# A change to a kernel

A Trainium2 kernel in raw Bass for eight cores. Each change is traced through the code before it is run; then its result is given, and at the end why.

## The inputs

From the reference program:

~~~python
D_MODEL = 1024
BATCH = 1
SEQ = 1024
DEPTH = 2
DEC_BATCH = 8
DEC_SEQ = 4
PAST_LEN = 512
PAGE_SIZE = 128
N_A_LAYERS = DEPTH // 2
N_B_LAYERS = DEPTH - N_A_LAYERS
SSM_GROUP = 16
SSM_GROUPS = D_MODEL // SSM_GROUP
SSM_STATE = 64
DT_MIN = 0.001
DT_MAX = 0.1
N_HEADS = 8
HEAD_DIM = D_MODEL // (2 * N_HEADS)
V_DIM = 2 * HEAD_DIM
Q_DIM = N_HEADS * 2 * HEAD_DIM
KV_DIM = Q_DIM + N_HEADS * V_DIM
D_FF = 4 * D_MODEL
NUM_BUCKETS = 32
MAX_DISTANCE = 128
Q_BLOCK = 128
N_MOD = 6
ALPHA = (2.0 * DEPTH) ** 0.25
BETA = (8.0 * DEPTH) ** -0.25
LN_EPS = 1e-5
NEG_INF = -1e30
kernel_name = "yoco_s5_diffattn_decoder_step"
~~~

The reference program's inputs, by name, type and shape, before any split over the cores:

~~~text
x_prompt: float32 [1, 1024, 1024]
x_sample: float32 [8, 4, 1024]
state_ssm_re: float32 [1, 8, 64, 64]
state_ssm_im: float32 [1, 8, 64, 64]
cache_k: float32 [40, 128, 8, 2, 64]
cache_v: float32 [40, 128, 8, 128]
page_table: int32 [8, 4]
c_prompt: float32 [1, 1024]
c_sample: float32 [8, 1024]
rel_bias: float32 [32, 8]
w_ada: float32 [2, 1024, 6144]
b_ada: float32 [2, 6144]
ln_g: float32 [2, 2, 1024]
ln_b: float32 [2, 2, 1024]
ssm_lam_re: float32 [1, 64, 64]
ssm_lam_im: float32 [1, 64, 64]
ssm_log_dt: float32 [1, 64]
ssm_b_re: float32 [1, 64, 64, 16]
ssm_b_im: float32 [1, 64, 64, 16]
ssm_c_re: float32 [1, 64, 16, 64]
ssm_c_im: float32 [1, 64, 16, 64]
ssm_d: float32 [1, 1024]
ssm_w_glu_a: float32 [1, 1024, 1024]
ssm_w_glu_b: float32 [1, 1024, 1024]
w_ada_kv: float32 [1024, 2048]
b_ada_kv: float32 [2048]
w_kv: float32 [1024, 2048]
attn_w_q: float32 [1, 1024, 1024]
attn_lam: float32 [1, 4, 64]
attn_subln_g: float32 [1, 128]
attn_w_o: float32 [1, 1024, 1024]
mlp_w1: float32 [2, 1024, 4096]
mlp_w2: float32 [2, 4096, 1024]
~~~

## The kernel

This version passes the check below. Parts that the changes do not touch are left out, as marked.

~~~python
import math
from contextlib import ExitStack, contextmanager
import numpy as np
import concourse.bass as bass
from concourse import mybir
F32 = mybir.dt.float32
F32R = mybir.dt.float32r
I32 = mybir.dt.int32
ALU = mybir.AluOpType
ACT = mybir.ActivationFunctionType
P = 128
D = 1024
KT = D // P
SEQ = 1024
NCORES = 8
NB, ST = 1, 4
NS = 8
NT = SEQ + NS
OWN = SEQ // NCORES
OT = OWN + NS
NCH = 3
CH = NT // NCH
LASTP = SEQ - 2 * CH
NC2 = 1 + NB
G, GC, NP = 64, 16, 64
GB = P // GC
L = 8
NCK = SEQ // L
H, HD, VD = 8, 64, 128
DFF = 4096
# ... lines 31 to 37 stand in the diff
LAM_INIT = 0.8 - 0.6 * math.exp(-0.3)
NMOD = 14
WC = 256
# ... lines 41 to 47 left out
NPT = EIS + 1
# ... lines 49 to 55 left out
    def turn(self, i, per_turn, before=0):
# ... lines 57 to 92 left out
def params_block(nc, a, m):
    MAG = 12582912.0
    with ExitStack() as c:
        sb = lambda n, s, d=F32: c.enter_context(nc.sbuf_tensor(n, s, d, side="right"))
# ... lines 97 to 101 left out
        rows = sb("prows", [G, NPT, P])
# ... lines 103 to 113 left out
        S = lambda n: signal(n)
# ... lines 115 to 119 left out
        turned, turned_out, silu_half, dve_chain, relx_set = S("p_turned"), S("p_turned_out"), S("p_silu"), S("p_dve"), S("p_relx")
# ... lines 121 to 136 left out
        for half, (x, y) in enumerate((("ssm_c_re", "ssm_c_im"), ("ssm_c_im", "ssm_c_re"))):
# ... lines 138 to 141 left out
        for half, (x, y) in enumerate((("state_ssm_re", "state_ssm_im"), ("state_ssm_im", "state_ssm_re"))):
# ... lines 143 to 147 left out
        def _(sp):
# ... lines 149 to 166 left out
        def _(pool):
# ... lines 168 to 177 left out
            wide = lambda j: m.modt[:, j * KT:(j + 1) * KT, 1:NC2].to_broadcast([P, KT, ST])
# ... lines 179 to 185 left out
        def _(act):
# ... lines 187 to 199 left out
            for t in range(2 * KT):
                act.activation(m.modt[:, t, :], m.ps[:, 7, t * NC2:(t + 1) * NC2], ACT.Identity,
                               bias=m.bat[:, t:t + 1]).then_inc(mod_added, 1)
# ... lines 203 to 405 left out
    layer, first = divmod(2 * D + n * WC, 6 * D)
    w = a["w_ada"][layer] if layer < 2 else a["w_ada_kv"]
    return w.rearrange("(k p) n -> p k n", p=P)[:, :, first:first + WC]
def ssm_block(nc, a, m):
    with ExitStack() as c:
        sb = lambda n, s, d=F32: c.enter_context(nc.sbuf_tensor(n, s, d, side="right"))
        signal = c.enter_context(semaphores(nc))
        S = lambda n: signal(n)
# ... lines 414 to 430 left out
        before = sb("before", [P, GB, NCK + 1])
# ... lines 432 to 557 left out
        def _(pe):
            pe.sem_inc(g_turned, 1)
            pe.sem_inc(y_done, 1)
            bank = lambda b, g: m.ps[:, b + g // 4, (g % 4) * P:(g % 4 + 1) * P]
# ... lines 562 to 629 left out
        def _(v):
# ... lines 631 to 653 left out
            def turn(i, s, last):
# ... lines 655 to 662 left out
                banks = lambda b: m.ps[:, b:b + 2, :].rearrange("p u (g c) -> p (u g) c", c=NCK)
# ... lines 664 to 708 left out
class Stream:
    def __init__(self, nc, c, name):
        sb = lambda n, d=F32: c.enter_context(nc.sbuf_tensor(f"{name}_{n}", [P, 2, KT * WC], d))
        self.raw, self.hi, self.lo = sb("wraw"), sb("whi", F32R), sb("wlo", F32R)
# ... lines 713 to 735 stand in the diff
        return tuple(x[:, n % 2].rearrange("p (k n) -> p k n", k=k) for x in (self.hi, self.lo))
def three_pass(pe, out, lhs, rhs, first, last):
# ... lines 738 to 740 left out
def chunk(n):
    return slice(n * CH, (n + 1) * CH)
def gated_add(v, ch, m, src, gate, tile, n, free, tmp):
# ... lines 744 to 749 left out
    v.scalar_tensor_tensor(xt[:, n * CH:n * CH + w], src[:, 0:w], gp, xt[:, n * CH:n * CH + w],
                           ALU.mult, ALU.add).then_inc(free, 1)
# ... lines 752 to 755 left out
class Norm:
# ... lines 757 to 761 left out
    def work(self, m, i):
# ... lines 763 to 775 left out
    def variance(self, pe, m, i):
# ... lines 777 to 779 left out
        work = self.work(m, i)
# ... lines 781 to 797 left out
    def modulate(self, act, m, i):
        act.wait_ge(self.scaled, i + 1)
        width = LASTP if i == NCH - 1 else CH
        work = self.work(m, i)
        for k in range(KT):
            q = act.activation(work[:, k, 0:width], m.x[:, k, i * CH:i * CH + width], ACT.Identity,
                               scale=m.cs[:, self.n, k, 0:1], bias=m.cb[:, self.n, k, 0:1])
        q.then_inc(self.h_ready, 1)
        act.wait_ge(self.h_ready, i + 1)
        if i == NCH - 1:
            act.wait_ge(self.samples_ready, 1)
        act.copy(m.hhi[:, :, chunk(i)], work).then_inc(self.hi_ready, 1)
# ... lines 810 to 821 left out
def modulations(v, ch, m):
    tt, ts = v.tensor_tensor, v.tensor_scalar
# ... lines 824 to 830 left out
def coefficients(v, ch, m):
    tt, ts = v.tensor_tensor, v.tensor_scalar
# ... lines 833 to 840 left out
    ts(m.lna[:, 0:24], m.lnt[:, 0:24], ALPHA, None, ALU.mult)
    ts(m.lna[:, 32:56], m.lnt[:, 32:56], ALPHA, None, ALU.mult)
# ... lines 843 to 849 stand in the diff
    ch(q)
# ... lines 851 to 861 stand in the diff
        S = lambda n: signal("f_" + n)
        tmp = c.enter_context(nc.sbuf_tensor("f_tmp", [P, NS], F32, side="right"))
        sig, prod = m.pair[:, 0:2], m.pair[:, 2:4]
        relu, sq = m.pair[:, 0:2], m.pair[:, 2:4]
        pair_done, sig_ready, pair_out, x_done, glu_sums = S("pair"), S("sig"), S("pair_out"), S("x_done"), S("glu_sums")
        up_done, down_done, relu_ready, bank_free, hid_hi, hid_lo, mlp_sums, gained = (
# ... lines 868 to 874 stand in the diff
        LATE = (NMOD - 2) * KT
        xrows = m.kt[:].rearrange("p h t -> p (h t)")[:, 0:SEQ // P * D].rearrange("p (t f) -> p t f", f=D)
        tiles = [(m.xsum[0:ST, 0:D], a["x_sample"].rearrange("b t f -> (b t) f"), SEQ, ST)]
# ... lines 878 to 887 left out
        HK, TURNS, UP, DOWN = 4, DFF // (4 * P), 4 * NCH, KT * NCH
# ... lines 889 to 894 left out
        KV0 = W1 + 4 * TURNS
        khi, klo = m.kk[:, 0], m.kk[:, 1]
# ... lines 897 to 908 stand in the diff
        def pieces(n):
            if n < W1:
                return glu_halves(a, st, n)
            if n < KV0:
                e, j = divmod(n - W1, 4)
                if j < 2:
                    parts, src = KT, w1[:, :, e * HK * P + j * WC:e * HK * P + (j + 1) * WC]
# ... lines 916 to 923 stand in the diff
            st.load(sp, 0, pieces(0))
            for t, (dst, src, _, _) in enumerate(tiles):
                sp.dma_start(dst, src).then_inc(row_in[t], 16)
                if t == 3:
# ... lines 928 to 946 stand in the diff
            def add_up(order, g, x_in, count, summed):
                t, n = order[g]
                pool.wait_ge(x_in, count)
                if t == 0:
                    pool.tensor_copy(m.xsum[:, chunk(n)], m.x[:, 0, chunk(n)]).then_inc(summed, 1)
                else:
                    pool.wait_ge(summed, order.index((t - 1, n)) + 1)
                    pool.tensor_tensor(m.xsum[:, chunk(n)], m.xsum[:, chunk(n)], m.x[:, t, chunk(n)], ALU.add).then_inc(summed, 1)
# ... lines 955 to 960 left out
            def hidden_low(e, first, last):
                for g in range(first, last):
                    f, n = ups[e][g]
                    pool.wait_ge(hid_hi, e * UP + g + 1)
                    pool.tensor_tensor(klo[:, f, chunk(n)], sq[:, g % 2], khi[:, f, chunk(n)].bitcast(F32),
                                       ALU.subtract).then_inc(hid_lo, 1)
# ... lines 967 to 979 left out
            for e in range(TURNS):
                if e > 0:
                    st.cut_lo(pool, W1 + 4 * e + 1)
                half = up_end(e, 0)
# ... lines 984 to 986 left out
                st.cut_lo(pool, W1 + 4 * e + 3)
                if e < LAST:
                    st.cut_lo(pool, W1 + 4 * e + 4)
# ... lines 990 to 997 stand in the diff
                act.wait_ge(pair_done, p + 1)
                if p >= 2:
                    act.wait_ge(pair_out, p - 1)
                act.activation(sig[:, p % 2], m.ps[:, 2 * (p % 3) + 1, 0:CH], ACT.Sigmoid).then_inc(sig_ready, 1)
            def squares(e, first, last):
                for g in range(first, last):
                    f, n = ups[e][g]
                    act.wait_ge(up_done, e * UP + g + 1)
                    act.activation(relu[:, g % 2], m.ps[:, g % 6, 0:CH], ACT.Relu).then_inc(relu_ready, 1)
                    act.wait_ge(bank_free, e * TURN + g + 1)
                    act.copy(khi[:, f, chunk(n)], sq[:, g % 2]).then_inc(hid_hi, 1)
            def keep_rows(first, last):
                for t in range(first, last):
                    _, _, start, n = tiles[t]
# ... lines 1012 to 1038 left out
            for e in range(TURNS):
                if e > 0:
                    st.cut_hi(act, W1 + 4 * e + 1, down_done, e * DOWN)
                half = up_end(e, 0)
# ... lines 1043 to 1054 left out
            st.cut_hi(act, KV0 + 1, down_done, TURNS * DOWN)
            norm1.modulate(act, m, 1)
# ... lines 1057 to 1066 stand in the diff
            def gate(p):
                t, n = pairs[p]
                v.wait_ge(sig_ready, p + 1)
                v.tensor_tensor(prod[:, p % 2], m.ps[:, 2 * (p % 3), 0:CH], sig[:, p % 2], ALU.mult).then_inc(pair_out, 1)
                v.wait_ge(pair_out, p + 1)
                gated_add(v, ch, m, prod[:, p % 2], 2, t, n, x_done, tmp[:])
            def hidden(e, first, last):
                for g in range(first, last):
                    v.wait_ge(relu_ready, e * UP + g + 1)
                    if e * UP + g >= 2:
                        v.wait_ge(hid_lo, e * UP + g - 1)
                    v.scalar_tensor_tensor(sq[:, g % 2], m.ps[:, g % 6, 0:CH], 0.0, relu[:, g % 2], ALU.max,
                                           ALU.mult).then_inc(bank_free, 1)
            def add(e, first, last):
                for g in range(first, last):
                    t, n = downs[e][g]
                    v.wait_ge(down_done, e * DOWN + g + 1)
                    gated_add(v, ch, m, m.ps[:, g % 6, 0:CH], 5, t, n, bank_free, tmp[:])
# ... lines 1085 to 1107 stand in the diff
            v.wait_ge(m.stored, 64)
            modulations(v, ch, m)
            v.sem_inc(mods_read, 1)
# ... lines 1111 to 1156 left out
            norm1.low_dve(v, m, 2)
            ch(v.tensor_copy(m.xo[:], m.x[:, :, NT - OT:NT]))
# ... lines 1159 to 1172 stand in the diff
            def glu_half(p, j):
                t, n = pairs[p]
# ... lines 1175 to 1179 left out
                hi, lo = halves(st.hi[:, t % 2]), halves(st.lo[:, t % 2])
# ... lines 1181 to 1188 left out
            def bank(e, g):
# ... lines 1190 to 1206 left out
            def down(e, first, last):
                for g in range(first, last):
# ... lines 1209 to 1212 left out
                    for k in range(HK):
                        if t == 0:
                            pe.wait_ge(hid_lo, e * UP + ups[e].index((k, n)) + 1)
# ... lines 1216 to 1218 left out
            def turn_keys(n, first):
                for h in range(H):
                    q = pe.transpose(m.ps[0:n, 6 + h // 4, (h % 4) * P:(h % 4 + 1) * P], m.kt[:, h, first:first + n], m.ident[:])
                q.then_inc(turned, 1)
# ... lines 1223 to 1239 stand in the diff
                        x = (m.hhi, m.hlo)
                        ends = k == 0, k == KT - 1
                        if what == "k":
                            q = three_pass(pe, m.ps[:, g % 6, 0:CH], [y[:, k, cols_] for y in w], [y[:, k, chunk(ck)] for y in x], *ends)
# ... lines 1244 to 1251 stand in the diff
                pe.wait_ge(row_in[t], 16)
                if t >= BEFORE - 1:
# ... lines 1254 to 1301 left out
            project(0, 1)
            norm1.mean(pe, m, 2, mlp_sums, 3 * KT)
# ... lines 1304 to 1311 stand in the diff
        signal = c.enter_context(semaphores(nc))
        S = lambda n: signal("t_" + n)
        KB = SEQ // P
# ... lines 1315 to 1328 left out
        bd, bias = sb("bd", [P, 2, SEQ]), sb("bias", [P, 2, SEQ])
        lg = [[sb(f"lg{s}{k}", [P, SEQ]) for k in range(2)] for s in range(2)]
        wt = sb("wt", [P, 2, KB, P])
        mx, nmx, sums, rec = sb("mx", [P, 2, 2]), sb("nmx", [P, 2, 2]), sb("sums", [P, 2, 2]), sb("rec", [P, 2, 2])
# ... lines 1333 to 1341 left out
        chain = S("dve")
        blk = c.enter_context(nc.Block())
        ck = a["cache_k"].rearrange("n p h c d -> (n p) (h c d)")
# ... lines 1345 to 1354 left out
        def _(sp):
# ... lines 1356 to 1371 left out
        def _(pool):
# ... lines 1373 to 1382 left out
        def _(act):
# ... lines 1384 to 1413 left out
        def _(pe):
# ... lines 1415 to 1435 left out
            flat = qbd[:].rearrange("p h x -> p (h x)")
# ... lines 1437 to 1500 left out
        def _(v):
            ch = Chain(v, chain)
            tt, ts, stt = v.tensor_tensor, v.tensor_scalar, v.scalar_tensor_tensor
# ... lines 1504 to 1519 left out
            for half in range(2):
                part = slice(half * HD, (half + 1) * HD)
# ... lines 1522 to 1526 left out
            def half_bias(h, u):
                s, half = h % 2, slice(u * 512, (u + 1) * 512)
# ... lines 1529 to 1550 left out
            for h in range(H):
# ... lines 1552 to 1564 left out
                if h == S_AT:
# ... lines 1566 to 1571 left out
                    ts(smax[:, 2:3], smax[:, 1:2], -1.0, None, ALU.mult).then_inc(s_soft, 1)
                if h == S_AT + 1:
                    v.wait_ge(s_exp, 1)
                    ch(v.reciprocal(ssum[:, 1:2], ssum[:, 0:1]))
                    ts(ls[:], ls[:], ssum[:, 1:2], rowlam[:, 0:1], ALU.mult, ALU.mult).then_inc(s_norm, 1)
# ... lines 1577 to 1581 left out
            v.tensor_copy(m.o[:, :, OWN:OWN + ST], m.ps[:, 6, 0:HS].rearrange("p (h t) -> p h t", t=ST)).then_inc(pv_out, 1)
            v.wait_ge(pv_out, 1)
def layer_block(nc, a, m):
    with ExitStack() as c:
# ... lines 1586 to 1604 stand in the diff
        slots = [(wo[:, :, n * WC:(n + 1) * WC], KT) for n in range(D // WC)]
        slots += [(w1[:, :, n * WC:(n + 1) * WC], KT) for n in range(DFF // WC)]
# ... lines 1607 to 1645 stand in the diff
            sp.dma_start(a["o_y_sample"].rearrange("b t f -> (b t) f"), srows[:]).then_inc(m.stored, 16)
# ... lines 1647 to 1681 stand in the diff
            tt, ts, stt = v.tensor_tensor, v.tensor_scalar, v.scalar_tensor_tensor
            ch(ts(gain[:], m.lnt[:, 64:65], 1.0 - LAM_INIT, None, ALU.mult))
            ch(v.tensor_copy(from_head[:], m.ident[0:H, 0:H].rearrange("h (j o) -> h j o", o=1).to_broadcast([H, H, P])))
            v.wait_ge(deviated, 1)
            v.reciprocal(hstd[:], hstd[:]).then_inc(inverse, 1)
            v.wait_ge(spread, 1)
# ... lines 1688 to 1760 stand in the diff
            v.tensor_copy(srows[:], m.ps[0:ST, 4:6, :].rearrange("p u q -> p (u q)")).then_inc(copied, 1)
        @blk.tensor
        def _(pe):
# ... lines 1764 to 1819 stand in the diff
                q = pe.transpose(m.ps[0:ST, 4 + k // 4, (k % 4) * P:(k % 4 + 1) * P], m.xo[:, k, OWN:OWN + ST], m.ident[:])
            q.then_inc(turned, 1)
class Mem:
    pass
def program(nc, a):
    with ExitStack() as c:
        sb = lambda n, s, d=F32: c.enter_context(nc.sbuf_tensor(n, s, d))
        m = Mem()
        m.stored = c.enter_context(nc.semaphore("outputs_stored"))
        m.ps = c.enter_context(nc.psum_tensor("ps", [P, 8, 512], F32))
        m.ident, m.ones = sb("ident", [P, P]), sb("ones", [P, P])
        m.eps = sb("eps", [P, 1])
        m.comb, m.valid = sb("comb", [2 * H * ST, H * ST]), sb("valid", [P, NCK])
        m.modt, m.bat = sb("modt", [P, NMOD * KT, NC2]), sb("bat", [P, NMOD * KT])
        m.lnt, m.lna = sb("lnt", [P, 65]), sb("lna", [P, 64])
        m.cs, m.cb = sb("cs", [P, 4, KT, NC2]), sb("cb", [P, 4, KT, NC2])
        with ExitStack() as held, ExitStack() as keys:
            with ExitStack() as ch:
                with ExitStack() as c1:
# ... lines 1839 to 1847 left out
                    with nc.sbuf_tensor("arows", [NC2, 2, D], F32, side="right") as m.arows:
                        with nc.sbuf_tensor("wada", [P, 2 * NSL, KT, WC], F32, side="right") as m.wada:
                            params_block(nc, a, m)
                    m.hhi, m.hlo = (ch.enter_context(nc.sbuf_tensor(n, [P, KT, NT], F32R)) for n in ("hhi", "hlo"))
# ... lines 1852 to 1858 stand in the diff
                m.x = xv[:, 0:KT * NT].rearrange("p (k t) -> p k t", t=NT)
                m.xsum = xv[:, KT * NT:(KT + 1) * NT]
                m.v = xv[:, 0:(SEQ // P + 1) * D].rearrange("p (t f) -> p t f", f=D)
                m.kk = sbh(keys, "kk", [P, 2, H // 2, NT], F32R)
                m.kt = nc.alloc_sbuf_tensor_at("kt", [P, H, NT], F32, offset=nc.sbuf_top)
# ... lines 1864 to 1867 left out
            m.wo0 = held.enter_context(nc.sbuf_tensor("wo0", [P, KT * WC], F32))
# ... lines 1869 to 1890 left out
    own.update(c_valid=valid, c_keymask=keymask)
    return {name + "_in": np.ascontiguousarray(x) for name, x in own.items()}
def kernel(**inputs):
# ... lines 1894 to 1910 left out
    for name, _ in _OUTS:
        parts = [x["out_" + name] for x in r]
# ... lines 1913 to 1917 left out
~~~

## The check

Each version is built for the chip and then run in the instruction-level simulator with its race detector on. The run must end, and the outputs must be finite and agree with the reference within bounds. A version can fail by a data race, a semaphore race, a deadlock, NaN or inf, wrong values, a read of memory that it has not written, or a refusal by the build. The simulator fills memory that was never written with NaN and refuses most reads of bytes that still belong to an earlier tile.

## Change 1, to the kernel above

~~~diff
--- before.py
+++ after.py
@@ -31,7 +31,8 @@
 PAGE = 128
 PAST = 512
 NPG = PAST // PAGE
-RING, CUTS = 6, 4
+RING = 12
+TW = OWN + ST
 ALPHA = (2.0 * 2) ** 0.25
 LN_EPS = 1e-5
 NEG = -1e30
@@ -713,23 +714,27 @@
         signal = c.enter_context(semaphores(nc))
         self.landed = [signal(f"{name}_landed0"), signal(f"{name}_landed1")]
         self.hi_ready, self.lo_ready = signal(f"{name}_hi_ready"), signal(f"{name}_lo_ready")
-    def load(self, sp, n, pieces):
+    def load(self, sp, n, pieces, free=None, count=None):
         if n >= 2:
-            sp.wait_ge(self.lo_ready, n - 1)
+            sp.wait_ge(free or self.lo_ready, count or n - 1)
         for dst, src in pieces:
             sp.dma_start(dst, src).then_inc(self.landed[n % 2], 16)
     def landed_by(self, n):
         glu = min(n, KT - 2 + n % 2)
         return 32 * (glu // 2 + 1) + 16 * (n // 2 - glu // 2)
-    def cut_hi(self, act, n, done=None, count=None):
-        act.wait_ge(self.landed[n % 2], self.landed_by(n))
+    def cut_hi(self, act, n, done=None, count=None, slot=None):
+        slot = n if slot is None else slot
+        act.wait_ge(self.landed[slot % 2], self.landed_by(slot))
         if done is not None:
             act.wait_ge(done, count)
-        act.copy(self.hi[:, n % 2], self.raw[:, n % 2]).then_inc(self.hi_ready, 1)
-    def cut_lo(self, pool, n):
+        act.copy(self.hi[:, n % 2], self.raw[:, slot % 2]).then_inc(self.hi_ready, 1)
+    def cut_lo(self, pool, n, slot=None):
+        slot = n if slot is None else slot
         pool.wait_ge(self.hi_ready, n + 1)
-        pool.tensor_tensor(self.lo[:, n % 2], self.raw[:, n % 2], self.hi[:, n % 2].bitcast(F32),
+        pool.tensor_tensor(self.lo[:, n % 2], self.raw[:, slot % 2], self.hi[:, n % 2].bitcast(F32),
                            ALU.subtract).then_inc(self.lo_ready, 1)
+    def wait_landed(self, pe, slot):
+        pe.wait_ge(self.landed[slot % 2], self.landed_by(slot))
     def wait_cut(self, pe, n):
         pe.wait_ge(self.lo_ready, n + 1)
     def parts(self, n, k):
@@ -843,7 +848,7 @@
     v.tensor_copy(m.lna[:, 24:32], m.lnt[:, 24:32])
     ch(v.tensor_copy(m.lna[:, 56:64], m.lnt[:, 56:64]))
 def modulate(v, ch, m, dst, n, tiles=slice(0, KT)):
-    parts = ((0, slice(0, OWN)), (1, slice(OWN, OT)))
+    parts = ((0, slice(0, OWN)), (1, slice(OWN, TW)))
     wide = lambda x, b, w: x[:, n, tiles, b:b + 1].to_broadcast([P, tiles.stop - tiles.start, w])
     for b, cols in parts:
         q = v.tensor_tensor(dst[:, tiles, cols], m.xo[:, tiles, cols], wide(m.cs, b, cols.stop - cols.start), ALU.mult)
@@ -851,11 +856,6 @@
     for b, cols in parts:
         q = v.tensor_tensor(dst[:, tiles, cols], dst[:, tiles, cols], wide(m.cb, b, cols.stop - cols.start), ALU.add)
     return q
-def two_pass(pe, out, w, x, first, last):
-    pe.matmul(out, w[0], x, start=first, stop=False)
-    return pe.matmul(out, w[1], x, start=False, stop=last)
-def both(m, bank, banks=1):
-    return [m.ps[:, bank:bank + banks, h * OT:(h + 1) * OT] for h in range(2)]
 def first_layer_block(nc, a, m, st):
     with ExitStack() as c:
         signal = c.enter_context(semaphores(nc))
@@ -868,7 +868,7 @@
             S("up"), S("down"), S("relu"), S("free"), S("hid_hi"), S("hid_lo"), S("mlp_sums"), S("gained"))
         done, kv_free, half_added, values_in = S("done"), S("kv_free"), S("half"), S("values_in")
         turned, copied = S("turned"), S("copied")
-        modulated, rounded, own_cut, chain = S("modulated"), S("rounded"), S("own_cut"), S("dve")
+        modulated, chain = S("modulated"), S("dve")
         norm0, norm1 = Norm(S, "n0", 0, 3), Norm(S, "n1", 1, 0)
         rows_turned, rows_copied, pads, arows_in, arows_turned, mods_read = (
             S("rows_turned"), S("rows_copied"), S("pads"), S("arows_in"), S("arows_turned"), S("mods_read"))
@@ -897,12 +897,15 @@
         up_end = lambda e, half: max(g for g, (f, _) in enumerate(ups[e]) if f // 2 == half) + 1
         last_a = max(g for g, (t, _) in enumerate(downs[-1]) if t < KT // 2) + 1
         TT, KS, QS, TPS = SEQ // P + 1, D // WC, D // WC, WC // P
-        SLOTS = 2 * KS + QS
+        order = [("k", s) for s in range(KS)] + [(what, s) for s in range(KS) for what in ("q", "v")]
+        SLOTS = len(order)
+        place = {x: n for n, x in enumerate(order)}
+        cut_of = {n: KV0 + sum(what != "q" for what, _ in order[:n]) for n, (what, _) in enumerate(order) if what != "q"}
         groups = [(n, "k", t, ck) for ck in range(NCH) for n in range(2) for t in range(TPS)]
-        groups += [(n, "k", t, ck) for n in range(2, KS) for ck in range(NCH) for t in range(TPS)]
-        groups += [(n, "v", t, 0) for n in range(KS, 2 * KS) for t in range(TT)]
-        groups += [(n, "q", t, 0) for n in range(2 * KS, SLOTS) for t in range(TPS)]
+        groups += [(n, what, t, ck) for n, (what, _) in enumerate(order) if n >= 2
+                   for ck in range(NCH if what == "k" else 1) for t in range(TT if what == "v" else TPS)]
         end = [max(g for g, x in enumerate(groups) if x[0] == n) + 1 for n in range(SLOTS)]
+        first_q = groups.index((place["q", 0], "q", 0, 0))
         rows = m.v[:, TT - 1, :]
         cols = lambda w: w.rearrange("(k p) n -> p k n", p=P)
         w1, w2, wk, wq = cols(a["mlp_w1"][0]), cols(a["mlp_w2"][0]), cols(a["w_kv"]), cols(a["attn_w_q"][0])
@@ -916,8 +919,9 @@
                 else:
                     parts, src = HK, w2[:, e * HK:(e + 1) * HK, (j - 2) * 512:(j - 1) * 512]
             else:
-                w, s = (wk, n - KV0) if n < KV0 + 2 * KS else (wq, n - KV0 - 2 * KS)
-                parts, src = KT, w[:, :, s * WC:(s + 1) * WC]
+                what, s = order[n - KV0]
+                s += KS * (what == "v")
+                parts, src = KT, (wq if what == "q" else wk)[:, :, s * WC:(s + 1) * WC]
             return [(st.raw[:, n % 2].rearrange("p (k n) -> p k n", k=parts), src)]
         @blk.sync
         def _(sp):
@@ -928,19 +932,30 @@
                     for b in range(NC2):
                         sp.dma_start(arows[:, b, :], a["s_mod"][b].rearrange("(r f) -> r f", f=P)).then_inc(arows_in, 16)
                     st.load(sp, 1, pieces(1))
-            for n in range(2, KV0 + 2 * KS + 2):
+            def load_projection(n):
+                before = n - 2
+                if before < 0:
+                    st.load(sp, KV0 + n, pieces(KV0 + n))
+                elif order[before][0] == "q":
+                    st.load(sp, KV0 + n, pieces(KV0 + n), done, end[before])
+                else:
+                    st.load(sp, KV0 + n, pieces(KV0 + n), st.lo_ready, cut_of[before] + 1)
+            for n in range(2, KV0):
                 st.load(sp, n, pieces(n))
-            sp.wait_ge(kv_free, end[2 * KS - 1])
-            row = P - NS
-            sp.dma_start(a["o_v_sample"].rearrange("b t h e -> (b t) (h e)"), m.v[row:row + ST, TT - 1, :]).then_inc(m.stored, 16)
-            sp.dma_start(m.vn, m.v[row:row + ST, TT - 1, :]).then_inc(values_in, 16)
-            sp.dma_start(a["o_v_prompt"][0].rearrange("p h e -> p (h e)"), m.v[:, TT - 2, :]).then_inc(m.stored, 16)
-            for n in range(KV0 + 2 * KS + 2, KV0 + SLOTS):
-                st.load(sp, n, pieces(n))
+            for n in range(place["v", 0] + 2):
+                load_projection(n)
             sp.wait_ge(copied, 1)
             sp.dma_start(a["o_k_prompt"][0].rearrange("p h c d -> p (h c d)"), rows).then_inc(m.stored, 16)
             sp.wait_ge(copied, 2)
-            sp.dma_start(a["o_k_sample"].rearrange("b t h c d -> (b t) (h c d)"), rows[0:ST]).then_inc(m.stored, 16)
+            sp.dma_start(a["o_k_sample"].rearrange("b t h c d -> (b t) (h c d)"), m.tail[32:32 + ST]).then_inc(m.stored, 16)
+            for n in range(place["v", 0] + 2, SLOTS):
+                load_projection(n)
+            sp.wait_ge(kv_free, end[SLOTS - 1])
+            row = P - NS
+            sp.dma_start(m.vn, m.v[row:row + ST, TT - 1, :]).then_inc(values_in, 16)
+            sp.dma_start(a["o_v_sample"].rearrange("b t h e -> (b t) (h e)"), m.v[row:row + ST, TT - 1, :]).then_inc(m.stored, 16)
+            sp.dma_start(a["o_v_prompt"][0].rearrange("p h e -> p (h e)"), m.v[:, TT - 2, :]).then_inc(m.stored, 16)
+            sp.wait_ge(values_in, 16)
             sp.wait_ge(m.stored, 64 + 32 + 32)
         @blk.gpsimd
         def _(pool):
@@ -990,8 +1005,9 @@
             add_mlp(0, last_a)
             st.cut_lo(pool, KV0)
             add_mlp(last_a, DOWN)
-            for n in range(KV0 + 1, KV0 + SLOTS):
-                st.cut_lo(pool, n)
+            for n in range(1, SLOTS):
+                if n in cut_of:
+                    st.cut_lo(pool, cut_of[n], KV0 + n)
         @blk.scalar
         def _(act):
             def sigmoid(p):
@@ -1057,10 +1073,10 @@
             norm1.square(act, m, 2)
             norm1.deviation(act, m, 2)
             norm1.modulate(act, m, 2)
-            act.wait_ge(modulated, 1)
-            act.copy(m.oh[:, :, 0, :], m.q).then_inc(rounded, 1)
+            held_by = {cut_of[n]: end[n] for n in cut_of}
             for n in range(2, SLOTS):
-                st.cut_hi(act, KV0 + n, done, end[n - 2])
+                if n in cut_of:
+                    st.cut_hi(act, cut_of[n], done, held_by[cut_of[n] - 2], KV0 + n)
         @blk.vector
         def _(v):
             ch = Chain(v, chain)
@@ -1085,23 +1101,21 @@
             def keep(first, last):
                 for g in range(first, last):
                     n, what, t, ck = groups[g]
-                    if what == "q" and n == 2 * KS and t == 0:
-                        v.wait_ge(own_cut, 1)
+                    s = order[n][1]
+                    if g == first_q:
                         v.wait_ge(turned, 1)
-                        v.wait_ge(values_in, 16)
-                        v.wait_ge(m.stored, 64 + 32)
                         v.tensor_copy(rows, m.ps[:, 6:8, :].rearrange("p u q -> p (u q)")).then_inc(copied, 1)
+                        v.wait_ge(turned, 2)
+                        v.tensor_copy(m.tail[32:32 + ST], m.ps[0:ST, 6:8, :].rearrange("p u q -> p (u q)")).then_inc(copied, 1)
                     v.wait_ge(done, g + 1)
                     if what == "k":
-                        q = v.tensor_copy(m.kt[:, n * TPS + t, chunk(ck)], m.ps[:, g % 6, 0:CH])
+                        q = v.tensor_copy(m.kt[:, s * TPS + t, chunk(ck)], m.ps[:, g % 6, 0:CH])
                     elif what == "v":
-                        q = v.tensor_copy(m.v[:, t, (n - KS) * WC:(n - KS + 1) * WC], m.ps[:, g % 6, 0:WC])
+                        if s == 0 and t == TT - 1:
+                            v.wait_ge(m.stored, 64 + 32)
+                        q = v.tensor_copy(m.v[:, t, s * WC:(s + 1) * WC], m.ps[:, g % 6, 0:WC])
                     else:
-                        h = (n - 2 * KS) * TPS + t
-                        x, y = both(m, g % 6)
-                        v.tensor_copy(m.q[:, h, :], x[:, 0]).then_inc(half_added, 1)
-                        v.wait_ge(half_added, h + 1)
-                        q = v.tensor_tensor(m.q[:, h, :], m.q[:, h, :], y[:, 0], ALU.add)
+                        q = v.tensor_copy(m.q[:, s * TPS + t, 0:TW], m.ps[:, g % 6, 0:TW])
                     q.then_inc(kv_free, 1)
             st.cut_lo(v, 0)
             v.wait_ge(arows_turned, 1)
@@ -1159,14 +1173,8 @@
             coef = lambda o: m.lna[:, o + KT:o + 2 * KT].rearrange("p (k o) -> p k o", o=1).to_broadcast([P, KT, OT])
             ch(v.tensor_tensor(m.xo[:], m.xo[:], coef(0), ALU.mult))
             ch(v.tensor_tensor(m.xo[:], m.xo[:], coef(32), ALU.add))
-            modulate(v, ch, m, m.q, 3).then_inc(modulated, 1)
-            keep(4, 12)
-            v.wait_ge(rounded, 1)
-            v.tensor_tensor(m.oh[:, :, 1, :], m.q, m.oh[:, :, 0, :].bitcast(F32), ALU.subtract).then_inc(own_cut, 1)
-            keep(12, len(groups))
-            v.wait_ge(turned, 2)
-            v.wait_ge(m.stored, 64 + 48)
-            v.tensor_copy(rows[0:ST], m.ps[0:ST, 6:8, :].rearrange("p u q -> p (u q)")).then_inc(copied, 1)
+            modulate(v, ch, m, m.oh, 3).then_inc(modulated, 1)
+            keep(4, len(groups))
         @blk.tensor
         def _(pe):
             halves = lambda x: [x[:, h * KT * P:(h + 1) * KT * P].rearrange("p (k n) -> p k n", n=P) for h in range(2)]
@@ -1223,17 +1231,24 @@
             def project(first, last):
                 for g in range(first, last):
                     n, what, t, ck = groups[g]
-                    if what == "q" and n == 2 * KS and t == 0:
-                        pe.wait_ge(own_cut, 1)
+                    if g == first_q:
+                        pe.wait_ge(kv_free, end[KS - 1])
                         turn_keys(P, SEQ - P)
-                    st.wait_cut(pe, KV0 + n)
+                        pe.wait_ge(copied, 1)
+                        turn_keys(ST, SEQ)
+                        pe.wait_ge(modulated, 1)
+                    if what == "q":
+                        st.wait_landed(pe, KV0 + n)
+                        w = st.raw[:, (KV0 + n) % 2].rearrange("p (k n) -> p k n", k=KT)
+                    else:
+                        st.wait_cut(pe, cut_of[n])
+                        w = st.parts(cut_of[n], KT)
                     if what == "k" and n == 0 and t == 0:
                         norm1.wait_input(pe, ck)
                     if g >= 6:
                         pe.wait_ge(kv_free, g - 5)
                     else:
                         pe.wait_ge(bank_free, TURNS * TURN + g - 5)
-                    w = st.parts(KV0 + n, KT)
                     start = t * P if t < TT - 1 else NT - P
                     cols_ = slice(t * P, (t + 1) * P)
                     for k in range(KT):
@@ -1244,8 +1259,7 @@
                         elif what == "v":
                             q = three_pass(pe, m.ps[:, g % 6, 0:WC], [y[:, k, start:start + P] for y in x], [y[:, k, :] for y in w], *ends)
                         else:
-                            q = two_pass(pe, m.ps[:, g % 6, 0:2 * OT], [y[:, k, cols_] for y in w],
-                                         m.oh[:, k].rearrange("p c t -> p (c t)"), *ends)
+                            q = pe.matmul(m.ps[:, g % 6, 0:TW], w[:, k, cols_], m.oh[:, k, 0:TW], start=ends[0], stop=ends[1])
                     q.then_inc(done, 1)
             def turn_row(t):
                 src, _, _, n = tiles[t]
@@ -1304,8 +1318,6 @@
             project(1, 4)
             norm1.variance(pe, m, 2)
             project(4, len(groups))
-            pe.wait_ge(copied, 1)
-            turn_keys(ST, SEQ)
 def attention_block(nc, a, m):
     with ExitStack() as c:
         sb = lambda n, s, d=F32: c.enter_context(nc.sbuf_tensor("t_" + n, s, d, side="right"))
@@ -1586,19 +1598,18 @@
         sb = lambda n, s, d=F32: c.enter_context(nc.sbuf_tensor("e_" + n, s, d, side="right"))
         signal = c.enter_context(semaphores(nc))
         S = lambda n: signal("e_" + n)
-        raw, whi, wlo = sb("raw", [P, RING, KT * WC]), sb("whi", [P, CUTS, KT * WC], F32R), sb("wlo", [P, CUTS, KT * WC], F32R)
+        raw = sb("raw", [P, RING, KT * WC])
         FT = DFF // P
-        hid, sq, part = sb("hid", [P, FT, 2, OT], F32R), sb("sq", [P, 2, 2, OT]), sb("part", [P, 2, WC // P, OT])
-        work, std, gain = sb("work", [P, KT, OT]), sb("std", [P, 2, OT]), sb("gain", [P, 1])
+        TPS = WC // P
+        hid, relu = sb("hid", [P, FT, TW]), sb("relu", [P, 2, TPS, TW])
+        work, sums, std, gain = sb("work", [P, KT, TW]), sb("sums", [P, KT, TW]), sb("std", [P, 2, TW]), sb("gain", [P, 1])
         rows, srows = sb("rows", [P, D]), sb("srows", [ST, D])
         landed = [S(f"landed{i}") for i in range(RING)]
-        hi_cut, lo_cut, used = S("hi_cut"), [S("lo_cut0"), S("lo_cut1")], S("used")
-        squared, summed, deviated, ready, rounded, oh_ready = (
-            S("squared"), S("summed"), S("deviated"), S("ready"), S("rounded"), S("oh"))
-        added, sq_ready, hid_hi, hid_lo, chain = S("added"), S("sq_r"), S("hid_hi"), S("hid_lo"), S("dve")
+        used, squared, summed, deviated, ready = S("used"), S("squared"), S("summed"), S("deviated"), S("ready")
+        added, relu_ready, hid_ready, y_ready, chain = S("added"), S("relu"), S("hid"), S("y"), S("dve")
         half_done, turned, copied, heads_set, inverse, spread = (
             S("half_done"), S("turned"), S("copied"), S("heads_set"), S("inverse"), S("spread"))
-        to_head, from_head, hstd = sb("to_head", [P, H, H]), sb("from_head", [H, H, P]), sb("hstd", [H, OT])
+        to_head, from_head, hstd = sb("to_head", [P, H, H]), sb("from_head", [H, H, P]), sb("hstd", [H, TW])
         blk = c.enter_context(nc.Block())
         cols = lambda w: w.rearrange("(k p) n -> p k n", p=P)
         wo, w1, w2 = cols(a["attn_w_o"][0]), cols(a["mlp_w1"][1]), cols(a["mlp_w2"][1])
@@ -1607,39 +1618,22 @@
         KPS = KT * WC // D
         slots += [(w2[:, n * KPS:(n + 1) * KPS, :], KPS) for n in range(FT // KPS)]
         NWO, NUP = D // WC, DFF // WC
-        TPS = WC // P
-        AHEAD = CUTS - 1
-        flat = lambda x: x.rearrange("p c t -> p (c t)")
         HALVES = (slice(0, KT // 2), slice(KT // 2, KT))
-        def cut_hi(act, n):
-            if n >= len(slots):
-                return
-            if n >= 1:
-                act.wait_ge(landed[n % RING], 16 * (n // RING + (n % RING > 0)))
-            if n >= CUTS:
-                act.wait_ge(used, n - CUTS + 1)
-            act.copy(whi[:, n % CUTS], m.wo0[:] if n == 0 else raw[:, n % RING]).then_inc(hi_cut, 1)
-        def cut_lo(engine, n, parity):
-            if n >= len(slots) or n % 2 != parity:
-                return
-            engine.wait_ge(hi_cut, n + 1)
-            engine.tensor_tensor(wlo[:, n % CUTS], m.wo0[:] if n == 0 else raw[:, n % RING], whi[:, n % CUTS].bitcast(F32),
-                                 ALU.subtract).then_inc(lo_cut[parity], 1)
+        xo = m.xo[:, :, 0:TW]
         @blk.gpsimd
         def _(pool):
             pool.memset(to_head[:], 0.0).then_inc(heads_set, 1)
             pool.wait_ge(heads_set, 1)
             pool.memset(to_head[:].rearrange("p h j -> p (h j)")[:, 0:H * H:H + 1], 1.0 / VD).then_inc(heads_set, 1)
-            for n in range(len(slots)):
-                cut_lo(pool, n, 0)
         @blk.sync
         def _(sp):
             for n, (src, k) in enumerate(slots):
                 if n == 0:
                     continue
-                if n >= RING:
-                    sp.wait_ge(lo_cut[n % 2], (n - RING) // 2 + 1)
-                sp.dma_start(raw[:, n % RING].rearrange("p (k n) -> p k n", k=k), src).then_inc(landed[n % RING], 16)
+                i = n - 1
+                if i >= RING:
+                    sp.wait_ge(used, n - RING + 1)
+                sp.dma_start(raw[:, i % RING].rearrange("p (k n) -> p k n", k=k), src).then_inc(landed[i % RING], 16)
             sp.wait_ge(copied, 1)
             sp.dma_start(a["o_y_prompt"][0], rows[:]).then_inc(m.stored, 16)
             sp.wait_ge(copied, 2)
@@ -1647,35 +1641,23 @@
             sp.wait_ge(m.stored, 64 + 32 + 32 + 32)
         @blk.scalar
         def _(act):
-            act.activation(work[:], m.o[:], ACT.Square).then_inc(squared, 1)
-            cut_hi(act, 0)
+            act.activation(work[:], m.o[:, :, 0:TW], ACT.Square).then_inc(squared, 1)
             act.wait_ge(summed, 1)
-            act.activation(hstd[:], m.ps[0:H, 0, 0:OT], ACT.Sqrt, bias=m.eps[0:H]).then_inc(deviated, 1)
-            act.wait_ge(ready, 1)
-            act.copy(m.oh[:, :, 0, :], work[:]).then_inc(rounded, 1)
-            for n in range(1, AHEAD):
-                cut_hi(act, n)
-            for n in range(NWO):
-                cut_hi(act, n + AHEAD)
-            def norm(i, last):
-                act.wait_ge(ready, 3 * i - 1)
+            act.activation(hstd[:], m.ps[0:H, 0, 0:TW], ACT.Sqrt, bias=m.eps[0:H]).then_inc(deviated, 1)
+            def norm(i):
+                act.wait_ge(ready, 2 * i - 1 if i == 1 else 4)
                 for tiles in HALVES:
-                    act.activation(work[:, tiles], m.xo[:, tiles], ACT.Square).then_inc(squared, 1)
+                    act.activation(work[:, tiles], xo[:, tiles], ACT.Square).then_inc(squared, 1)
                 act.wait_ge(summed, 2 * i + 1)
-                act.activation(std[:, 0, :], m.ps[:, 1, 0:OT], ACT.Sqrt, bias=m.eps[:]).then_inc(deviated, 1)
-                if not last:
-                    for half, tiles in enumerate(HALVES):
-                        act.wait_ge(ready, 3 * i + half)
-                        act.copy(m.oh[:, tiles, 0, :], work[:, tiles]).then_inc(rounded, 1)
-            norm(1, False)
-            for n in range(NUP + 1):
-                cut_hi(act, NWO + n + AHEAD)
-                if n >= 1:
-                    act.wait_ge(sq_ready, n)
-                    act.copy(hid[:, (n - 1) * TPS:n * TPS, 0, :], sq[:, (n - 1) % 2]).then_inc(hid_hi, 1)
-            for n in range(NWO + NUP + 1 + AHEAD, len(slots)):
-                cut_hi(act, n)
-            norm(2, True)
+                act.activation(std[:, 0, :], m.ps[:, 1, 0:TW], ACT.Sqrt, bias=m.eps[:]).then_inc(deviated, 1)
+            norm(1)
+            for n in range(NUP):
+                act.wait_ge(used, NWO + n + 1)
+                if n >= 2:
+                    act.wait_ge(hid_ready, n - 1)
+                b = (n * TPS) % 8
+                act.activation(relu[:, n % 2], m.ps[:, b:b + TPS, 0:TW], ACT.Relu).then_inc(relu_ready, 1)
+            norm(2)
         @blk.vector
         def _(v):
             ch = Chain(v, chain)
@@ -1688,73 +1670,47 @@
             for j in range(3):
                 n = min(3, H - 3 * j)
                 heads = slice(3 * j, 3 * j + n)
-                q = stt(work[:, heads], m.o[:, heads], gain[:, 0:1], m.ps[:, 1 + j, 0:n * OT].rearrange("p (h t) -> p h t", t=OT),
-                        ALU.mult, ALU.mult)
+                q = stt(m.oh[:, heads, 0:TW], m.o[:, heads, 0:TW], gain[:, 0:1],
+                        m.ps[:, 1 + j, 0:n * TW].rearrange("p (h t) -> p h t", t=TW), ALU.mult, ALU.mult)
             q.then_inc(ready, 1)
-            v.wait_ge(rounded, 1)
-            tt(m.oh[:, :, 1, :], work[:], m.oh[:, :, 0, :].bitcast(F32), ALU.subtract).then_inc(oh_ready, 1)
-            for n in range(1, AHEAD):
-                cut_lo(v, n, 1)
             def gated(t, n, gate):
-                lo, hi = both(m, t, n)
-                sums = work[:, t:t + n, :]
                 g = lambda b, w: m.modt[:, gate * KT + t:gate * KT + t + n, b:b + 1].to_broadcast([P, n, w])
-                parts = ((0, slice(0, OWN)), (1, slice(OWN, OT)))
-                ch(v.tensor_copy(sums, lo))
-                ch(tt(sums, sums, hi, ALU.add))
-                for b, c_ in parts:
-                    q = tt(sums[:, :, c_], sums[:, :, c_], g(b, c_.stop - c_.start), ALU.mult)
+                for b, c_ in ((0, slice(0, OWN)), (1, slice(OWN, TW))):
+                    q = tt(sums[:, t:t + n, c_], m.ps[:, t:t + n, c_], g(b, c_.stop - c_.start), ALU.mult)
                 ch(q)
-                return tt(m.xo[:, t:t + n, :], m.xo[:, t:t + n, :], sums, ALU.add)
+                return tt(xo[:, t:t + n, :], xo[:, t:t + n, :], sums[:, t:t + n, :], ALU.add)
             for n in range(NWO):
-                cut_lo(v, n + AHEAD, 1)
                 v.wait_ge(used, n + 1)
                 gated(n * TPS, TPS, 8).then_inc(added, 1)
-            wide = lambda x: x.rearrange("p (o t) -> p o t", o=1).to_broadcast([P, KT, OT])
+            wide = lambda x: x.rearrange("p (o t) -> p o t", o=1).to_broadcast([P, KT, TW])
             def norm(i, n, last):
                 v.wait_ge(summed, 2 * i)
-                tt(m.xo[:], m.xo[:], wide(m.ps[:, 0, 0:OT]), ALU.subtract).then_inc(ready, 1)
+                tt(xo, xo, wide(m.ps[:, 0, 0:TW]), ALU.subtract).then_inc(ready, 1)
                 v.wait_ge(deviated, i + 1)
                 ch(v.reciprocal(std[:, 1, :], std[:, 0, :]))
                 for tiles in HALVES:
-                    ch(tt(m.xo[:, tiles], m.xo[:, tiles], wide(std[:, 1, :])[:, tiles], ALU.mult))
+                    ch(tt(xo[:, tiles], xo[:, tiles], wide(std[:, 1, :])[:, tiles], ALU.mult))
                     if not last:
-                        modulate(v, ch, m, work, n, tiles).then_inc(ready, 1)
+                        modulate(v, ch, m, m.oh, n, tiles).then_inc(ready, 1)
+                for k in range(KT):
+                    q = ts(xo[:, k, :], xo[:, k, :], m.lna[:, n * KT + k:n * KT + k + 1],
+                           m.lna[:, 32 + n * KT + k:32 + n * KT + k + 1], ALU.mult, ALU.add)
+                    if last and k % (KT // 2) == KT // 2 - 1:
+                        q.then_inc(y_ready, 1)
                 if not last:
-                    for half, tiles in enumerate(HALVES):
-                        v.wait_ge(rounded, 2 * i + half)
-                        tt(m.oh[:, tiles, 1, :], work[:, tiles], m.oh[:, tiles, 0, :].bitcast(F32), ALU.subtract).then_inc(oh_ready, 1)
-                for k in range(KT):
-                    q = ts(m.xo[:, k, :], m.xo[:, k, :], m.lna[:, n * KT + k:n * KT + k + 1],
-                           m.lna[:, 32 + n * KT + k:32 + n * KT + k + 1], ALU.mult, ALU.add)
-                    if last and k == KT // 2 - 1:
-                        q.then_inc(oh_ready, 1)
-                ch(q)
+                    ch(q)
             v.wait_ge(added, NWO)
             norm(1, 2, False)
-            def hidden_low(n):
-                v.wait_ge(hid_hi, n + 1)
-                tt(hid[:, n * TPS:(n + 1) * TPS, 1, :], sq[:, n % 2], hid[:, n * TPS:(n + 1) * TPS, 0, :].bitcast(F32),
-                   ALU.subtract).then_inc(hid_lo, 1)
             for n in range(NUP):
-                cut_lo(v, NWO + n + AHEAD, 1)
-                v.wait_ge(used, NWO + n + 1)
-                lo, hi = both(m, (n * TPS) % 8, TPS)
-                both_added = part[:, n % 2]
-                ch(v.tensor_copy(both_added, lo))
-                ch(tt(both_added, both_added, hi, ALU.add))
-                stt(sq[:, n % 2], both_added, 0.0, both_added, ALU.max, ALU.mult).then_inc(sq_ready, 1)
-                if n >= 1:
-                    hidden_low(n - 1)
-            hidden_low(NUP - 1)
-            for n in range(NWO + NUP + AHEAD, len(slots)):
-                cut_lo(v, n, 1)
+                v.wait_ge(relu_ready, n + 1)
+                b = (n * TPS) % 8
+                stt(hid[:, n * TPS:(n + 1) * TPS, :], m.ps[:, b:b + TPS, 0:TW], 0.0, relu[:, n % 2], ALU.max, ALU.mult
+                    ).then_inc(hid_ready, 1)
             for t, sem, count in ((0, half_done, 1), (KT // 2, used, len(slots))):
                 v.wait_ge(sem, count)
                 gated(t, KT // 2, 11).then_inc(added, 1)
             v.wait_ge(added, NWO + 2)
             norm(2, 3, True)
-            v.sem_inc(oh_ready, 1)
             v.wait_ge(turned, 1)
             v.tensor_copy(rows[:], m.ps[:, 2:4, :].rearrange("p u q -> p (u q)")).then_inc(copied, 1)
             v.wait_ge(turned, 2)
@@ -1764,56 +1720,57 @@
             pe.wait_ge(heads_set, 2)
             pe.wait_ge(squared, 1)
             for h in range(H):
-                q = pe.matmul(m.ps[0:H, 0, 0:OT], to_head[:, h, :], work[:, h, :], start=(h == 0), stop=(h == H - 1))
+                q = pe.matmul(m.ps[0:H, 0, 0:TW], to_head[:, h, :], work[:, h, :], start=(h == 0), stop=(h == H - 1))
             q.then_inc(summed, 1)
             pe.wait_ge(inverse, 1)
             for h in range(H):
-                q = pe.matmul(m.ps[:, 1 + h // 3, (h % 3) * OT:(h % 3 + 1) * OT], from_head[:, h, :], hstd[:], start=True, stop=True)
+                q = pe.matmul(m.ps[:, 1 + h // 3, (h % 3) * TW:(h % 3 + 1) * TW], from_head[:, h, :], hstd[:], start=True, stop=True)
             q.then_inc(spread, 1)
             def weights(n, k):
-                pe.wait_ge(lo_cut[n % 2], n // 2 + 1)
-                return [x[:, n % CUTS].rearrange("p (k n) -> p k n", k=k) for x in (whi, wlo)]
-            def columns(n, bank, x):
+                if n == 0:
+                    return m.wo0[:].rearrange("p (k n) -> p k n", k=k)
+                i = n - 1
+                pe.wait_ge(landed[i % RING], 16 * (i // RING + 1))
+                return raw[:, i % RING].rearrange("p (k n) -> p k n", k=k)
+            def columns(n, bank):
                 w = weights(n, KT)
                 for j in range(TPS):
                     for k in range(KT):
                         if n == NWO and j == 0:
-                            pe.wait_ge(oh_ready, 2 + k // (KT // 2))
-                        q = two_pass(pe, m.ps[:, bank + j, 0:2 * OT], [y[:, k, j * P:(j + 1) * P] for y in w],
-                                     flat(x[:, k]), k == 0, k == KT - 1)
+                            pe.wait_ge(ready, 3 + k // (KT // 2))
+                        q = pe.matmul(m.ps[:, bank + j, 0:TW], w[:, k, j * P:(j + 1) * P], m.oh[:, k, 0:TW],
+                                      start=(k == 0), stop=(k == KT - 1))
                 q.then_inc(used, 1)
             def norm(i):
                 for k in range(KT):
                     pe.wait_ge(added, k // TPS + 1 if i == 1 else NWO + 1 + k // (KT // 2))
-                    q = pe.matmul(m.ps[:, 0, 0:OT], m.ones[:], m.xo[:, k, :], start=(k == 0), stop=(k == KT - 1))
+                    q = pe.matmul(m.ps[:, 0, 0:TW], m.ones[:], xo[:, k, :], start=(k == 0), stop=(k == KT - 1))
                 q.then_inc(summed, 1)
                 for k in range(KT):
                     pe.wait_ge(squared, 2 * i + k // (KT // 2))
-                    q = pe.matmul(m.ps[:, 1, 0:OT], m.ones[:], work[:, k, :], start=(k == 0), stop=(k == KT - 1))
+                    q = pe.matmul(m.ps[:, 1, 0:TW], m.ones[:], work[:, k, :], start=(k == 0), stop=(k == KT - 1))
                 q.then_inc(summed, 1)
-            pe.wait_ge(oh_ready, 1)
+            pe.wait_ge(ready, 1)
             for n in range(NWO):
-                columns(n, n * TPS, m.oh)
+                columns(n, n * TPS)
             norm(1)
             for n in range(NUP):
                 if n >= 4:
-                    pe.wait_ge(sq_ready, n - 3)
-                columns(NWO + n, (n * TPS) % 8, m.oh)
-            pe.wait_ge(sq_ready, NUP)
+                    pe.wait_ge(hid_ready, n - 3)
+                columns(NWO + n, (n * TPS) % 8)
+            pe.wait_ge(hid_ready, NUP)
             for n in range(FT // KPS):
                 w = weights(NWO + NUP + n, KPS)
-                pe.wait_ge(hid_lo, n * KPS // TPS + 1)
                 for t in range(KT):
                     for k in range(KPS):
                         f = n * KPS + k
-                        q = two_pass(pe, m.ps[:, t, 0:2 * OT], [y[:, k, t * P:(t + 1) * P] for y in w],
-                                     flat(hid[:, f]), f == 0, f == FT - 1)
+                        q = pe.matmul(m.ps[:, t, 0:TW], w[:, k, t * P:(t + 1) * P], hid[:, f, :], start=(f == 0), stop=(f == FT - 1))
                     if n == FT // KPS - 1 and t == KT // 2 - 1:
                         q.then_inc(half_done, 1)
                 q.then_inc(used, 1)
             norm(2)
             for k in range(KT):
-                pe.wait_ge(oh_ready, 4 + k // (KT // 2))
+                pe.wait_ge(y_ready, 1 + k // (KT // 2))
                 q = pe.transpose(m.ps[:, 2 + k // 4, (k % 4) * P:(k % 4 + 1) * P], m.xo[:, k, 0:OWN], m.ident[:])
             q.then_inc(turned, 1)
             for k in range(KT):
@@ -1852,7 +1809,7 @@
                     ssm_block(nc, a, m)
                 st = Stream(nc, ch, "first")
                 sbh = lambda stack, n, s, d=F32: stack.enter_context(nc.sbuf_tensor(n, s, d, side="right"))
-                m.xo, m.oh = sbh(held, "xo", [P, KT, OT]), sbh(held, "oh", [P, KT, 2, OT], F32R)
+                m.xo, m.oh = sbh(held, "xo", [P, KT, OT]), sbh(held, "oh", [P, KT, OT])
                 m.pair = sbh(held, "pair", [P, 4, CH])
                 m.q = m.pair[:].rearrange("p n t -> p (n t)")[:, 0:H * OT].rearrange("p (h t) -> p h t", t=OT)
                 xv = sbh(keys, "xv", [P, (KT + 1) * NT])
~~~

### Trace

1. The diff, hunk by hunk.
- Constants: `RING = 12`, `TW = OWN + ST` = 132; `CUTS` goes.
- `Stream`: `load` takes a free/count pair, the cuts take `slot`, `wait_landed` is new.
- `modulate` covers columns 0:132; `two_pass` and `both` go.
- First layer, setup: `order`, `place`, `cut_of`, `first_q`; q weights are used uncut.
- First layer, sync: new load order, key stores before value stores, `m.tail[32:32+ST]` as staging.
- First layer, pool/act: cut only k and v slots.
- First layer, vector/tensor: q is one matmul of width 132; both key turns sit at `first_q`.
- Layer block: uncut weights, 12 raw slots; `hid`, `relu`, `work`, `sums`, `std` at 132; semaphores `ready`, `relu_ready`, `hid_ready`, `y_ready`.
- Program: `m.oh` becomes F32 [P, KT, OT].

2. Order and cut numbers. KS = QS = 4, so order is k0 k1 k2 k3 q0 v0 q1 v1 q2 v2 q3 v3, SLOTS = 12. `cut_of` maps 0..3 to KV0..KV0+3, then 5, 7, 9, 11 to KV0+4..KV0+7. `place["v", 0]` is 5. Cut buffers alternate by cut number and raw buffers by slot number. `held_by[cut_of[n] - 2]` for n = 5 is `held_by[KV0+2]` = `end[2]`, the last reader of that cut buffer; for n = 11 it is `held_by[KV0+5]` = `end[7]`. Both are right.

3. Raw reuse. Slot n = 2 waits `lo_ready` for KV0+1, the end of k0's cut. n = 6 follows q0 in the same raw half and waits `done, end[4]`, after the PE's direct reads. n = 7 follows v0 and waits `lo_ready` KV0+5, which is v0's low cut. n = 11 follows v2 and waits KV0+7. The low cut itself follows the high cut, so both readers are finished. Closed.

4. Does the store sequence deadlock? SP loads 0..6 and blocks at n = 6 on q0. At `first_q` PE waits `kv_free` >= `end[3]`, turns the prompt keys, waits `copied` 1, turns the samples, waits `modulated` 1. DVE has issued `modulate(...).then_inc(modulated, 1)` before `keep(4, ...)`; in `keep` it waits `turned` 1, copies, waits `turned` 2, copies to `m.tail`, then waits `done`. PE needs nothing from SP beyond slot 4, already loaded. q0 ends, SP loads 6, stores both key pieces, and DVE's `m.stored` >= 96 at v0's last tile is met by those two alone: value stores are issued later. v0's slot 5 was loaded before the stores. No cycle.

5. `rows` is `m.v[:, TT - 1, :]`. Could v0 overwrite it under the key store? `if s == 0 and t == TT - 1: v.wait_ge(m.stored, 64 + 32)` closes it; v1 follows on the same queue. Banks 6 and 7: the sample turn waits `copied` 1, the DVE copy waits `turned` 2. Closed. `m.tail` has its allocation in left-out lines, so its extent and other readers cannot be checked.

6. q operands. `w` is a raw F32 view and `m.oh` is now F32; the output is 132 fp32 columns, inside one 2 KiB bank. `wait_landed` covers the weights and `modulated` the activations. DVE copies into `m.q[..., 0:TW]` after `done`.

7. Layer block space. Weight buffers were (6+4+4)·8192 = 114688 bytes and are now 12·8192 = 98304; `hid` drops from 34816 to 16896. `relu` is 2·2·132·4 = 2112, `sums` 8·132·4 = 4224. The total shrinks.

8. Ring. Weight n uses i = n-1; n = 1 gives raw 0 and landed count 16. n = 13 gives i = 12, raw 0, with SP waiting `used` >= 13-12+1 = 2, the end of slot 1. n = NWO+NUP = 20 gives i = 19, raw 7, landed 32, after `used` 9, which slot 8 gives. Closed.

9. Hidden loop. n = 0 uses banks 0-1, n = 3 banks 6-7, n = 4 banks 0-1 with `pe.wait_ge(hid_ready, 1)`. ACT reads after `used` NWO+n+1, and DVE reads the same banks after `relu_ready` n+1, so they do not meet. `relu[:, n % 2]` reuse at n = 2 waits `hid_ready` 1. At n = 15 the same distances hold. The Trainium skill's PSUM page makes any two engines on one bank and quadrant a collision, reads included; these waits keep them apart.

10. Count `ready`. The head scaling gives 1 (`q.then_inc(ready, 1)`). `norm(1, 2, False)` gives 2 at `tt(xo, xo, wide(m.ps[:, 0, 0:TW]), ALU.subtract).then_inc(ready, 1)`, then 3 and 4 for the two `modulate` halves. `norm(2, 3, True)` gives 5 at the subtract. PE's `ready, 3 + k // (KT // 2)` asks for 3 and 4, which matches and also places the banks 0-1 reads before reuse.

11. Does ACT wait for the centred `xo`? Its line is `act.wait_ge(ready, 2 * i - 1 if i == 1 else 4)`. For i = 1 the value is 1, not the subtract's 2. For i = 2 it is 4, not 5. The removed line asked 3·i - 1, that is 2 and 5, with the same production counts.

12. Does another wait supply the missing edge for i = 1? ACT's sequence is Square of `m.o`, `summed` 1, Sqrt with `deviated` 1, `ready` 1, then `act.activation(work[:, tiles], xo[:, tiles], ACT.Square)`. The head scaling sets `ready` to 1 before PE even issues `columns(0, 0)`. None of these waits covers `gated(n * TPS, TPS, 8)`, whose last instruction writes `xo[:, t:t + n, :]` after `used` n+1, nor the subtract over all of `xo`. After `deviated` 1, DVE next waits for ACT at `deviated` 2, after the subtract. ACT's read of `xo` and DVE's writes are therefore unordered both ways.

13. Second trip. ACT leaves the hidden loop after `used` 20 and `hid_ready` 14, and `ready` is already 4. It reads `xo` with no edge to DVE's `gated(0, 4, 11)`, `gated(4, 4, 11)` or the second subtract. The same race recurs. `summed` 2·i+1 protects only the later Sqrt.

14. Remaining spots. `y_ready` reaches 1 and 2 at k = 3 and k = 7, matching `1 + k // (KT // 2)`. Head spread takes 3·132 = 396 columns, within a bank. `sums` is written by DVE alone, apart from `work`. The down projection writes banks 0-7 after `hid_ready` 16.

15. Ranking. The certain fault is the unordered ACT read of `xo` against DVE's writes, first in norm 1. Squares of uncentred values would also spoil the variance, but the race detector meets the overlap earlier than the output comparison. The only unseen matter is `m.tail`. The forecast is a data race on `xo`.

Verdict before the run: it fails with a data race (chance of passing: 3 in 100).

### Result

The version failed with a data race.

~~~text
RaceCondition: Single-core race (core 0)
WRITE(xo) without proper synchronization with prior op READ(xo) which is Activation instruction #597, but this WRITE is only synchronized with Activation instructions through #596.
Prior Instruction I-15385 : ACT Activation wait:S[e_ready]>=1 out=[dt.float32@e_work_set:[[1056, 128], [1, 528]]] in=[dt.float32@xo_set:[[1088, 128], [136, 4], [1, 132]], 0, 1, 0] func=ActivationFunctionType.Square  update:S[e_squared]++1
Current Instruction I-15456 : DVE TensorTensor wait:S[e_dve]>=3 out=[dt.float32@xo_set:[[1088, 128], [136, 2], [1, 132]]] in=[dt.float32@xo_set:[[1088, 128], [136, 2], [1, 132]], dt.float32@e_sums_set:[[1056, 128], [1, 264]]] op=AluOpType.add  update:S[e_added]++1
~~~

## Trying a fix

Steps 11 and 12 found this fault: the message's Activation read of `xo`, waiting for `e_ready` >= 1, meets the DVE add that raises `e_added`. The wait must ask for the subtract's own counts, 2 and 5. `3 * i - 1` supplies both, which also mends the second trip of step 13.

~~~diff
--- before.py
+++ after.py
@@ -1646,5 +1646,5 @@
             act.activation(hstd[:], m.ps[0:H, 0, 0:TW], ACT.Sqrt, bias=m.eps[0:H]).then_inc(deviated, 1)
             def norm(i):
-                act.wait_ge(ready, 2 * i - 1 if i == 1 else 4)
+                act.wait_ge(ready, 3 * i - 1)
                 for tiles in HALVES:
                     act.activation(work[:, tiles], xo[:, tiles], ACT.Square).then_inc(squared, 1)
~~~

`ready` rises to 2 and 5 only at the two subtracts, so ACT squares a centred `xo`, and `deviated` holds back DVE's next write. No cycle arises: each subtract needs only `summed` 2 or 4, raised by the mean matmuls before PE asks for squares. The ring, bank and `y_ready` counts hold when recounted. What remains is a later fault hidden by this one, or left-out lines such as those around `m.tail`. Chance of passing: 88 in 100.

The patched version passed the check.

The run confirms that with waits for 2 and 5 the whole program passes the check; it was not run on a chip. The patch cures the fault on both trips and keeps the change: it restores the removed form of this one wait and gives up only the early start of the squares, which was the race. No run tested the second trip's wait alone, so the race at count 4 was never shown by itself.

## Why change 1 failed

A wait on a counting semaphore orders its engine only after the increments up to the count asked for, so a reader of the centred `xo` has to ask for at least the count of the subtract, unless another wait orders it after the subtract. This rests on the code's counts and on the overview page of the Trainium skill: engines run in parallel and synchronize only through semaphores. Before the change, the removed wait for those counts protected both trips. A chip would be harmed: ACT could square `xo` before the adds and the centring, giving a wrong variance (not run).

The trace in hindsight. Steps 10 to 12 decided it, and they hold: they set ACT's two waits against the order of the increments and found no other edge. Step 13's second race was never reached by the failing run; the patched version waits for 5 there and does not have it. Step 5 left `m.tail` open because its allocation lies in left-out lines. The patched version keeps those lines unchanged, so that doubt is settled for the check, though not for the chip.

To carry over. When a rewrite replaces a wait formula on a shared counting semaphore, even where the increments keep their counts as `ready` did here, list every increment in order with its value and evaluate the new formula for each trip, checking that it reaches the increment of the producer of the data read, or that another wait orders the read after that producer.
